# A change to a kernel

A Trainium2 kernel in raw Bass. Each change is traced through the code before it is run; then its result is given, and at the end why.

## The inputs

From the reference program:

~~~python
D_MODEL = 1024
BATCH = 1
SEQ = 1024
DEPTH = 2
N_MIXERS = 2
N_LRU_LAYERS = (DEPTH + N_MIXERS - 1) // N_MIXERS
N_RWKV_LAYERS = DEPTH // N_MIXERS
D_RNN = 1280
LRU_BLOCKS = 10
LRU_BLOCK = D_RNN // LRU_BLOCKS
CONV_WIDTH = 4
LRU_C = 8.0
LRU_MIN_RAD = 0.9
LRU_MAX_RAD = 0.999
RW_HEAD = 64
RW_HEADS = D_MODEL // RW_HEAD
LORA_DECAY = 64
LORA_AAA = 64
LORA_MV = 32
LORA_GATE = 160
N_SHIFT_MIX = 6
RW_GN_EPS = 64e-5
D_FF = ((8 * D_MODEL // 3 + 255) // 256) * 256
D_PLE = 256
RMS_EPS = 1e-6
_first_inputs = first_inputs
_narrow_inputs = first_inputs
DEPTH_2 = 1
CONV_WIDTH_2 = D_MODEL
CONV_SIZE = 31
SSM_WIDTH = D_MODEL // 2
SSM_GROUP = 16
SSM_GROUPS = SSM_WIDTH // SSM_GROUP
SSM_STATE = 64
DT_MIN = 0.001
DT_MAX = 0.1
LN_EPS = 1e-5
IN_SPLITS = (2 * CONV_WIDTH_2, CONV_WIDTH_2, SSM_WIDTH, SSM_WIDTH, D_MODEL, D_MODEL)
IN_WIDTH = sum(IN_SPLITS)
IN_OFFSETS = [int(v) for v in np.cumsum(IN_SPLITS)[:-1]]
_drawn_inputs = setup_inputs
def setup_inputs(seed=0):
    out = dict(first_inputs(seed))
    for name, value in second_inputs(seed + 1).items():
        if name != "x":
            out[name + "_2"] = value
    return out
def setup_inputs(seed=0):
    import zlib
    import numpy as np
    out = dict(_drawn_inputs(seed))
    spreads = {}
    factors = {'conv_b_2': 5.302,
     'conv_ln_gain_2': 3.648,
     'conv_ln_bias_2': 8.0,
     'ssm_lambda_re_2': 64.0,
     'ssm_lambda_im_2': 40.872,
     'ssm_log_dt_2': 44.208,
     'ssm_b_re_2': 57.296,
     'ssm_b_im_2': 58.672,
     'ssm_c_re_2': 58.928,
     'ssm_c_im_2': 56.64,
     'b_ssm_glu_2': 61.1,
     'post_norm_gain_2': 3.592}
    for name, (base, spread) in spreads.items():
        noise = np.random.default_rng([zlib.crc32(name.encode()), seed]).standard_normal(out[name].shape)
        drawn = base * np.exp(spread * noise) if base else spread * noise
        out[name] = jnp.asarray(drawn.astype(out[name].dtype))
    for name, factor in factors.items():
        out[name] = (out[name] * factor).astype(out[name].dtype)
    return out
~~~

## The kernel

This version passes the check below. Parts that the changes do not touch are left out, as marked.

~~~python
import numpy as np
import concourse.bass as bass
from concourse import mybir
from contextlib import ExitStack
P = 128
T = 1024
HALF = 512
D = 1024
DT = D // P
RNN = 1280
RT = RNN // P
FF = 2816
# ... lines 13 to 21 left out
CHUNK = 64
HEAD = 64
# ... lines 24 to 48 left out
    def at(self, n):
        return self.base + n
    def passed(self, n):
        self.base += n
# ... lines 53 to 59 left out
def build(nc, A, out, stop=None, start=None):
# ... lines 61 to 64 left out
    with ctx:
# ... lines 66 to 93 left out
            def at(self, name, shape, dt, kib):
                return nc.alloc_sbuf_tensor_at(name, shape, dt, offset=self.base + int(kib * 1024))
# ... lines 96 to 119 left out
        pc = sb("rw_pc", [P, DT, T // CHUNK])
# ... lines 121 to 126 left out
        def after(name, n):
            s = sig(name)
            return s.sem, s.at(n)
        def tick(name, by=1):
            return sig(name).sem, by
        def passed(counts):
            for name, n in counts.items():
                sig(name).passed(n)
# ... lines 135 to 145 left out
        class Flow:
# ... lines 147 to 193 left out
            def hi(self, act, upto):
                while self.next_hi <= min(upto, len(self.strips) - 1):
# ... lines 196 to 201 left out
                    act.activation(self.slot(whi, n), self.raw[n], ACT.Copy).then_inc(*tick("w_hi"))
# ... lines 203 to 213 left out
            def half(self, turn, h):
                return ps[self.bank_of[turn]][:, h, :]
# ... lines 216 to 250 left out
            def passed(self):
                n, j = len(self.strips), len(self.loads)
                passed({"w_in_0": 16 * ((j + 1) // 2), "w_in_1": 16 * (j // 2), "w_hi": n, "w_lo": n, "w_mm": n})
                passed({f"ps_out_{a}": n for a, n in enumerate(self.uses)})
# ... lines 255 to 403 left out
            def passed(self):
                n = len(self.units)
                passed({f"q_in_{k}": 16 * n for k in range(4)})
                passed({"q_sum": 4 * n, "q_x": n, "q_p": n, "q_u": n, "q_c22": 2 * n, "q_7a": n})
        class FastOperand:
# ... lines 409 to 427 left out
            def high(self, act, i, j):
                act.wait_ge(*{0: after("n_raw", j + 1), 1: after("n_raw", 2 * j + 5), 4: after("n_raw", 2 * j + 6),
                              2: after("n_t", j + 1), 3: after("n_t", 2 * j + 6)}[i])
                act.activation(self.hx[i][:, j, :], self.lr[i][:, j, :], ACT.Copy).then_inc(*tick("n_hi"))
            def high_whole(self, act, i):
                act.wait_ge(*after("n_t", 16 if i == 6 else 20))
                act.activation(self.hx[i][:, :, :], self.lr[i][:, :, :], ACT.Copy).then_inc(*tick("n_hi"))
# ... lines 435 to 497 left out
            def passed(self):
                passed({"n_sq": DT, "n_sum": DT - 1, "n_raw": 12, "n_t": 20, "n_hi": 22, "n_lo": 12, "n_late": 4,
                        "n_norm": 1, "n_rms": 1})
        class LateOperand(FastOperand):
# ... lines 502 to 507 left out
            def high(self, act, i, j):
                act.wait_ge(*{0: after("n_raw", j + 1), 1: after("n_raw", j + 5), 2: after("n_t", j + 1)}[i])
                act.activation(self.hx[i][:, j, :], self.lr[i][:, j, :], ACT.Copy).then_inc(*tick("n_hi"))
            def high_whole(self, act, i):
                act.wait_ge(*(after("n_raw", 12) if i == 4 else after("n_t", {5: 8, 3: 12, 6: 16}[i])))
                act.activation(self.hx[i][:, :, :], self.lr[i][:, :, :], ACT.Copy).then_inc(*tick("n_hi"))
            def kept_first(self, act):
                act.wait_ge(*after("w_mm", self.room + 1))
# ... lines 516 to 523 left out
            def late(self, dve, fast):
                dve.wait_ge(*after("w_mm", self.room + 1))
# ... lines 526 to 544 left out
            def passed(self):
                passed({"n_sq": DT, "n_sum": DT - 1, "n_raw": 12, "n_t": 16, "n_hi": 16, "n_lo": 12, "n_late": 4,
                        "n_norm": 1, "n_rms": 1})
        HX = dram("ffn_x", [len(FAST_GROUPS), 7, P, 4, HALF])
        class FastFeed:
            FIRST = (0, 2, 1, 3, 4, 5, 6)
            def __init__(self, W, l, fast, X, Z, lr, room):
# ... lines 552 to 556 left out
                for g, (at, half) in enumerate(FAST_GROUPS):
                    for j in range(half):
                        i = at + j
                        self.place.append((g, j))
                        first = g == j == 0
# ... lines 562 to 585 left out
            def emit(self, block, tail, ahead=3):
                W, X, Z, fast, lr = self.W, self.X, self.Z, self.fast, self.lr
# ... lines 588 to 652 left out
                def _(act):
# ... lines 654 to 665 left out
                    def high(v, i):
                        act.wait_ge(*after(f"x7_in_{i}", 16 * v))
                        act.activation(part(hx, v, i), part(lr, v, i), ACT.Copy).then_inc(*tick("x7_hi"))
# ... lines 669 to 725 left out
                    act.activation(ph, p, ACT.Copy).then_inc(*tick("p_hi"))
# ... lines 727 to 743 left out
                def _(dve):
# ... lines 745 to 860 left out
                    for m in range(DT):
# ... lines 862 to 866 left out
                        Z.scaled(dve, t, at_gate[m]).then_inc(*W.out(W.turn_of[at_gate[m]]))
# ... lines 868 to 874 left out
            def passed(self):
                n, out = self.inner, self.count - self.inner
                passed({"p_in": 16, "p_hi": 1, "p_lo": 1, "gate_act": DT, "ple_done": DT, "q_g": 2 * n, "q_silu": 2 * n,
                        "q_v": n, "q_h": 2 * n, "q_t": 4 * n, "hx_g": 32 * n, "hx_e": 16 * n, "hx_s": 16 * n,
                        "q_c11": out, "q_efree": out, "q_sfree": out, "x7_hi": 21, "x7_lo": 21})
                passed({f"x7_in_{i}": 48 for i in range(7)})
# ... lines 881 to 916 left out
            def passed(self):
                passed({"tail_sq": DT, "tail_sum": DT - 1, "tail_mean": 1, "tail_r": 1})
        R_ = dram("rwd_r", [DT, P, T])
        PAIRS = T // (2 * CHUNK)
        QD = dram("rw_arbkv", [PAIRS, P, DT, 5, 2 * CHUNK])
# ... lines 922 to 933 left out
        class SsmPrepare:
# ... lines 935 to 996 left out
            def states_out_of(self, act, c):
# ... lines 998 to 1001 left out
                act.activation(self.two[:, :, :].rearrange("p z n -> p (z n)"), W.flat(turn), ACT.Copy).then_inc(*W.out(turn))
# ... lines 1003 to 1020 left out
            def on_vector(self, dve):
# ... lines 1022 to 1123 left out
                def feed(c):
# ... lines 1125 to 1127 left out
                    mul(self.dg[:, :, :], const[0:SSM_H, 0, 0:SSM_H].unsqueeze(1).to_broadcast(dims),
                        self.dd[:, 8 * c:8 * c + 8].unsqueeze(2).to_broadcast(dims))
# ... lines 1130 to 1138 left out
                def turn_table():
                    ch(dve.memset(rot[:, 0, :, 0:1], 1.0))
                    ch(dve.memset(rot[:, 1, :, 0:1], 0.0))
                    for i in range(7):
                        m = 1 << i
                        r = self.tmp[:, 0:SQ * m].rearrange("p (q c) -> p q c", q=SQ)
                        wr, wi = (rp[:, 3 + i, z, :].unsqueeze(2).to_broadcast([P, SQ, m]) for z in range(2))
# ... lines 1146 to 1168 left out
            def passed(self):
                passed({"sp_in": 48, "sp_dt": 1, "sp_angle": 1, "sp_mag": 1, "sp_sin": 2, "sp_chain": self.chain.n, "sp_rot": 1})
                passed({n: SU for n in ("sp_va", "sp_bt_mm", "sp_cq", "sp_gd_mm", "sp_gd")})
                passed({n: 16 * SU for n in ("sp_bt_out", "sp_cq_out", "sp_rot_out", "sp_gd_out")})
                passed({"h_kept": 16 * DT})
# ... lines 1174 to 1180 left out
        class ScanRoom:
            def __init__(self, at):
                self.G = at("sc_G", [P, 4, 2, DT, P], fp32, 32)
                self.Z = at("sc_Z", [P, 2, DT, HEAD], fp32, 64)
                self.ops = at("sc_ops", [P, DT, 5, 2 * CHUNK], fp32, 72)
                self.rt = at("sc_rt", [P, DT, 2 * CHUNK], fp32, 92)
                self.mask = at("sc_mask", [P, 2, CHUNK], fp32, 96)
                self.level = at("sc_level", [P, 5, CHUNK], fp32, 184.75)
                self.first = at("sc_first", [P, CHUNK], fp32, 96.5)
                self.eye = at("sc_eye", [P, CHUNK], fp32, 97)
                self.UV = at("sc_UV", [P, 4, 2, DT, HEAD], fp32, 97.25)
                self.XX = at("sc_XX", [P, 4, DT, CHUNK], fp32, 113.25)
                self.XT = at("sc_XT", [P, 3, 2, DT, CHUNK], fp32, 121.25)
                self.NT = at("sc_NT", [P, 5, DT, CHUNK], fp32, 133.25)
# ... lines 1195 to 1201 stand in the diff
        class TimeMixIn:
            MU = {"r": 0, "w": 1, "k": 2, "v": 3, "a": 4, "g": 5}
            def __init__(self, W, xh, xl, tail, pre, stage, early, late, prepare, last_rv, scan):
                self.W, self.xh, self.xl, self.tail, self.pre, self.stage, self.prepare = W, xh, xl, tail, pre, stage, prepare
# ... lines 1206 to 1208 left out
                self.pex, self.late, self.reset = late
# ... lines 1210 to 1266 left out
            def side(self, pe, m):
# ... lines 1268 to 1273 left out
                for wp, xp in ((whi, xh), (whi, xl), (wlo, xh)):
                    for h in range(2):
                        for j, t in enumerate(turns):
# ... lines 1277 to 1279 left out
                            if j == 0 and h == 1 and wp is wlo:
                                mm.then_inc(*tick("sa_mm"))
# ... lines 1282 to 1324 left out
            def emit(self, block, last_read):
# ... lines 1326 to 1329 left out
                pex, reset = self.pex, self.reset
# ... lines 1331 to 1357 left out
                def _(sp):
# ... lines 1359 to 1390 left out
                    def store_first_pair(m):
                        for i, (name, j) in enumerate((("ks", 0), ("aa", 2), ("rr", 1), ("ab", 3))):
                            sp.wait_ge(*after("op_q", 4 * m + i + 1))
                            src = r_tile(m) if name == "rr" else L[name](m % 2)
                            sp.dma_start(scan.ops[:, m, j, :], src[:, 0:2 * CHUNK]).then_inc(*tick("scan_in_b", 16))
                    def scan_first():
# ... lines 1397 to 1404 left out
                        for k, name in ((0, "scan_in_a"), (4, "scan_in_b")):
                            n = 4 if k == 0 else 2
                            sp.dma_start(scan.ops[:, k:k + n, :, :].rearrange("p m j t -> p (m j t)"),
                                         QD[0, :, k:k + n, :, :].rearrange("p m j t -> p (m j t)")).then_inc(*tick(name, 16))
                        sp.dma_start(scan.ops[:, DT - 2:DT, 4, :], QD[0, :, DT - 2:DT, 4, :]).then_inc(*tick("scan_in_b", 16))
# ... lines 1410 to 1425 left out
                def _(pe):
# ... lines 1427 to 1440 left out
                    def inner(m):
                        self.side(pe, m)
                        pe.wait_ge(*after("op_sq", m + 1))
# ... lines 1444 to 1451 left out
                    def key_sum(m):
                        pe.wait_ge(*after("op_rk", m + 1))
# ... lines 1454 to 1486 left out
                def _(act):
                    def x_high(z, k, src):
                        act.wait_ge(*x_free(z, k))
                        act.activation(xh[:, k, :], src, ACT.Copy).then_inc(*tick("tm_hi"))
# ... lines 1491 to 1509 left out
                    def hidden(j):
                        p = pre[j % 2]
                        act.wait_ge(*after("lora_pre", j + 1))
                        if j == 0:
                            act.activation(p[0:HEAD, :], p[0:HEAD, :], ACT.Tanh).then_inc(*tick("lora_act"))
# ... lines 1515 to 1517 left out
                        act.activation(hid[j][0], p, ACT.Copy).then_inc(*tick("lora_hi"))
                    def put(key, turn, dst):
# ... lines 1520 to 1523 left out
                        act.activation(stage[j % 3], W.flat(turn), ACT.Copy).then_inc(*W.out(turn))
                        act.wait_ge(*W.freed(turn))
                        act.dma_start(dst, in_pairs(stage[j % 3])).then_inc(*tick(f"tm_out_{j % 3}", 16))
                    def put_gate(j):
# ... lines 1528 to 1531 left out
                        act.activation(gates_kept[j], W.flat(turn), ACT.Copy).then_inc(*W.out(turn))
                    def key_out(m):
# ... lines 1534 to 1538 left out
                        act.activation(L["kk"](z), W.flat(turn), ACT.Square, scale=pcol("rw_k_k", m)).then_inc(*tick("op_sq"))
                        if m >= 2:
                            act.wait_ge(*op_free("ks", m))
                        act.activation(L["ks"](z), W.flat(turn), ACT.Copy).then_inc(*W.out(turn))
                        W.hi(act, n + (3 if m < DT - 1 else 2))
                    def gates_out(m):
                        z, n = m % 2, at["sa", m]
                        for name, turn, bias in (("sw", W.turn_of[n], "rw_w0"), ("aa", self.a_turn[m], "rw_a0")):
                            act.wait_ge(*(after("sa_mm", m + 1) if name == "sw" else after("w_mm", n + 1)))
                            if m >= 2:
                                act.wait_ge(*(after("op_rksum", m - 1) if name == "sw" else op_free("aa", m)))
# ... lines 1550 to 1557 left out
                        act.activation(L["ab"](z), L["aa"](z), ACT.Identity, scale=pcol("rw_k_a", m), bias=ka1[:, m:m + 1])\
                           .then_inc(*tick("op_ab"))
                    def powers(m):
# ... lines 1561 to 1563 left out
                        act.wait_ge(*after("op_log", m + 1))
                        act.activation(L["kk"](z), L["kk"](z), ACT.Exp, scale=-0.5).then_inc(*tick("op_root"))
                        act.wait_ge(*after("op_s", m + 1))
                        if m >= 2:
                            act.wait_ge(*after("op_q", 4 * m - 4))
# ... lines 1569 to 1575 stand in the diff
                            W.hi(act, at["sa", m] + (3 if m < DT - 2 else 2))
                    self.first_highs(act, range(3, DT))
                    tail.scalar_root(act)
                    W.hi(act, at_lora[2])
                    moved(0)
# ... lines 1581 to 1640 left out
                def _(dve):
# ... lines 1642 to 1678 left out
                    def run_sums(m):
                        z = m % 2
                        dve.wait_ge(*after("op_n2", m + 1))
# ... lines 1682 to 1686 left out
                        dve.tensor_tensor_scan(out=L["ss"](z), data0=reset, data1=L["sw"](z), initial=0.0,
                                               op0=ALU.mult, op1=ALU.add).then_inc(*tick("op_s"))
                    def before(m):
                        z = m % 2
                        dve.wait_ge(*after("op_ab", m + 1))
                        dve.tensor_tensor(L["ab"](z), L["ab"](z), L["ks"](z), ALU.mult).then_inc(*tick("op_k2"))
                        dve.wait_ge(*after(f"op_r_in_{z}", 16 * (m // 2 + 1)))
                        dve.wait_ge(*after("op_k2", m + 1))
                        dve.wait_ge(*after("op_s", m + 1))
                        dve.scalar_tensor_tensor(out=L["sw"](z), in0=r_tile(m), scalar=pcol("rw_r_k", m), in1=L["ab"](z),
                                                 op0=ALU.mult, op1=ALU.mult).then_inc(*tick("op_rk"))
                    def bonus(m):
                        z, turn = m % 2, self.rk_turn[m]
                        dve.wait_ge(*after("op_rksum", m + 1))
                        dve.wait_ge(*after(f"op_v_in_{z}", 16 * (m // 2 + 1)))
                        dve.tensor_tensor(v_tile(m), W.flat(turn), v_tile(m), ALU.mult).then_inc(*W.out(turn))
                    def finish_keys(m):
                        z = m % 2
                        ks, kk = L["ks"](z), L["kk"](z)
                        dve.wait_ge(*after("op_pi", m + 1))
                        dve.wait_ge(*after("op_rk", m + 1))
# ... lines 1708 to 1711 left out
                        dve.scalar_tensor_tensor(out=by_chunk(ks), in0=by_chunk(kk), scalar=-1.0, in1=pex[:, z, :, 0:CHUNK],
                                                 op0=ALU.mult, op1=ALU.mult).then_inc(*tick("op_q"))
                    def finish_rest(m):
# ... lines 1715 to 1721 left out
                        dve.tensor_tensor(by_chunk(rr), by_chunk(rr), pex[:, z, :, 1:1 + CHUNK], ALU.mult).then_inc(*tick("op_q"))
# ... lines 1723 to 1754 left out
                    dve.memset(pex[:, :, :, 0:1], 1.0).then_inc(*tick("op_consts"))
                    dve.wait_ge(*after("op_consts", 1))
                    dve.memset(reset[:, 0:T:CHUNK], 0.0).then_inc(*tick("op_consts"))
# ... lines 1758 to 1778 left out
                    bonus(DT - 1)
            def passed(self):
                n = len(self.stored)
                passed({f"tm_out_{s}": 16 * ((n - s + 2) // 3) for s in range(3)})
# ... lines 1783 to 1790 stand in the diff
        @stage
        def first_layer():
            PART = (5, 5)
            with ExitStack() as c:
# ... lines 1795 to 1834 left out
                pex = at("op_p", [P, 2, T // CHUNK, 1 + CHUNK], fp32, 136)
# ... lines 1836 to 1841 left out
                X = Operand(W, 0, "norm_mix0", xh, xl, rms[:, 0, :], rms[:, 1, :])
                Y = FastOperand(W, "norm_ffn0", fh, fl, fr, ftmp[:, :], rms[:, 0, :], rms[:, 1, :])
                Z = Operand(W, 1, "norm_ple0", zh, zl, rms[:, 0, :], up[:, :], gate[:, :], rms[:, 1, :])
# ... lines 1845 to 1854 left out
                for j in range(2):
                    first = sum(PART[:j]) * P
                    at_out.append([W.strip(A["hawk_out"][m, :, first:first + PART[j] * P], PART[j]) for m in range(DT)])
                fast = Fast(W, fraw, fe, fs, fh, fl)
                F = FastFeed(W, 0, fast, Y, Z, fr, (p[:, :, :], ph[:, :, :], pl_[:, :, :], gate[:, :], up[:, :], fg))
# ... lines 1860 to 1862 left out
                room = ScanRoom(at)
# ... lines 1864 to 1874 left out
                with nc.Block() as block:
# ... lines 1876 to 1939 left out
                    def _(act):
# ... lines 1941 to 1953 left out
                        def y_high(n):
# ... lines 1955 to 1957 left out
                            act.activation(ys[n][0], raw_y[n], ACT.Copy).then_inc(*tick("y_hi"))
# ... lines 1959 to 2038 left out
                    def _(dve):
# ... lines 2040 to 2082 left out
                        def conv(n):
                            if n > 0:
                                dve.wait_ge(*after("conv", 4 * n))
                            dve.tensor_copy(rec[:, 0:3], col(9, n).to_broadcast([P, 3])).then_inc(*tick("rec_lead"))
# ... lines 2087 to 2168 left out
        @stage
        def rwkv_scan(QD, pc, o, room):
            NC = T // CHUNK
            PAIRS = NC // 2
            LEVELS = 5
# ... lines 2174 to 2180 stand in the diff
            eight = [b.rearrange("p (m t) -> p m t", m=DT) for b in bank]
            four = [b.rearrange("p (m t) -> p m t", m=4) for b in bank]
            paired = [b.rearrange("p (e g t) -> p e g t", e=2, g=4) for b in bank]
            AT, RTS, BT, KT, VT = range(5)
            TURNED = {"B": BT, "K": KT, "V": VT}
            STEPS = ((0, 0), (1, 2), (2, 4), (0, 1), (1, 3))
            def half(e):
                return slice(e * HEAD, (e + 1) * HEAD)
            def by_m(t):
                return t.unsqueeze(1).to_broadcast([P, DT, CHUNK])
# ... lines 2191 to 2196 left out
            def chunk(n):
                return 0 <= n < NC
# ... lines 2199 to 2203 left out
            PERIODS = range(NC + 3)
# ... lines 2205 to 2229 left out
            for n in PERIODS:
                if chunk(n - 3) and n - 3 < NC - 1:
                    claim(("S", n - 3))
                if chunk(n + 1):
                    claim_score(n + 1)
                if chunk(n - 2):
                    claim(("Z", n - 2))
# ... lines 2237 to 2243 left out
            def place(key):
                return 4 + turn[key] % RING
# ... lines 2246 to 2255 left out
                return after(f"ring_{t % RING}", used(t) + incs[t])
            with nc.Block() as block:
                @block.sync
                def _(sp):
# ... lines 2260 to 2285 stand in the diff
                    def score(n):
                        x = ops[:, :, :, (n % 2) * CHUNK:(n % 2 + 1) * CHUNK]
                        for h in range(2):
                            if n < 2:
# ... lines 2290 to 2297 left out
                            for m in range(4 * h, 4 * h + 4):
                                for z, src in enumerate((BT, KT)):
                                    for e in range(2):
                                        r = half(1 - e if z == 0 else e)
                                        mm = pe.matmul(four[place(("score", n, h, e))][r, m - 4 * h, :].rearrange("p (j t) -> p j t", j=2),
                                                       x[half(e), m, src, :], x[half(e), m, AT:RTS + 1, :],
                                                       start=True, stop=True)
                            mm.then_inc(*tick("pe_score"))
                    def in_time(p, name):
# ... lines 2307 to 2311 left out
                        for m in range(DT):
                            for e in range(2):
                                mm = pe.transpose(eight[place(("time", p, name, e))][:, m, :],
                                                  ops[half(e), m, TURNED[name], :], seye[half(e), :])
                        mm.then_inc(*tick("pe_time"))
                    def grow(w):
                        cw, lw = w
                        iw = order[w]
                        if lw == 0:
                            pe.wait_ge(*after("sc_turned", 2 * cw + 2))
# ... lines 2322 to 2328 left out
                    def spread(x):
# ... lines 2330 to 2334 left out
                        for m in range(DT):
                            for e in range(2):
                                mx = pe.matmul(part_of_tile(eight[2 + ix % 2][half(e), m, :], lx, 1), Wt[lx][half(e), m, :],
                                               part_of_tile(XX[half(e), cx % 4, m, :], lx, 1), start=True, stop=True)
                        mx.then_inc(*tick("pe_XX"))
                    def inverse(w, x):
                        if w is not None:
                            grow(w)
# ... lines 2343 to 2361 stand in the diff
                        pe.wait_ge(*gone(("Z", n)))
                        enter(pe, ("U", n))
                        for m in range(DT):
                            for e in range(2):
                                mm = pe.matmul(eight[place(("U", n))][half(1 - e), m, :], XX[half(e), n % 4, m, :], Z[half(e), n % 2, m, :],
                                               start=True, stop=True)
                        mm.then_inc(*tick("pe_U"))
                    def state(n):
                        pe.wait_ge(*gone(("U", n)))
                        pe.wait_ge(*gone(("time", n // 2, "B", 1)))
# ... lines 2372 to 2388 stand in the diff
                        pe.wait_ge(*gone(("U", n)))
                        for m in range(DT):
                            for e in range(2):
                                mm = pe.matmul(eight[place(("y", n))][half(e), m, :], UV[:, n % 4, e, m, :],
                                               G[:, n % 4, e, m, CHUNK:2 * CHUNK], start=False, stop=(m == DT - 1), skip_group_check=True)
                        mm.then_inc(*tick("pe_y"))
                    score(0)
                    in_time(0, "K")
                    for n in PERIODS:
                        inverse(step(n, 0), before(n, 0))
                        if chunk(n - 3):
                            if n - 3 < NC - 1:
# ... lines 2401 to 2419 left out
                def _(act):
                    def w_out(w):
# ... lines 2422 to 2428 left out
                        for q in range(2):
                            for e in range(2):
                                act.activation(part_of_two(Wt[l][half(e), q:DT:2, :], l), part_of_two(paired[i % 2][half(q), e, :, :], l),
                                               ACT.Copy).then_inc(*tick("sc_W"))
                    def to_xx(n):
# ... lines 2434 to 2436 left out
                        for e in range(2):
                            act.activation(XX[half(e), n % 4, :, :], G[half(1 - e), n % 4, e, :, 0:CHUNK], ACT.Copy).then_inc(*tick("sc_raw"))
                    def to_gx(n):
# ... lines 2440 to 2443 left out
                        for e in range(2):
                            act.activation(Gx[n % 4][half(1 - e), :, :], G[half(1 - e), n % 4, e, :, 0:CHUNK], ACT.Copy).then_inc(*tick("sc_raw"))
                    def time_out(p, name, e, a):
                        dst = UV if name == "V" else BK
                        act.wait_ge(*after("pe_time", 3 * p + 1 + ("K", "B", "V").index(name)))
                        if p >= 2:
                            act.wait_ge(*(after("pe_y", 2 * p - 2) if name == "V" else after("pe_S", 2 * p - 3 + a)))
                        act.activation(dst[half(1 - e if name == "B" else e), (2 * p + a) % 4, e, :, :],
                                       eight[place(("time", p, name, e))][half(a), :, :], ACT.Copy).then_inc(*out(("time", p, name, e)))
                    def z_out(n):
                        act.wait_ge(*after("pe_Z", n + 1))
                        if n == 0:
                            act.wait_ge(*after("op_out_ab_0", 0))
                        act.activation(Z[:, n % 2, :, :], eight[place(("Z", n))], ACT.Copy).then_inc(*out(("Z", n)))
# ... lines 2458 to 2461 left out
                    def y_out(n):
                        act.wait_ge(*after("pe_y", n + 1))
                        act.activation(o[:, :, n * CHUNK:(n + 1) * CHUNK], eight[place(("y", n))], ACT.Copy).then_inc(*out(("y", n)))
# ... lines 2465 to 2502 left out
                def _(pl):
# ... lines 2504 to 2506 left out
                    def begin(n):
                        x = XX[:, n % 4, :, :]
                        pl.wait_ge(*after("sc_raw", 4 * n + 2))
                        pl.tensor_tensor(x, x, by_m(sfirst[:, :]), ALU.mult).then_inc(*tick("sc_first"))
                        pl.wait_ge(*after("sc_first", n + 1))
                        pl.tensor_tensor(x, x, by_m(seye[:, :]), ALU.add).then_inc(*tick("sc_eye_added"))
                    def level(w):
# ... lines 2514 to 2517 left out
                        pl.wait_ge(*after("sc_raw", 4 * n + 4))
                        if i >= NTS:
                            pl.wait_ge(*after("pe_W", i - NTS + 1))
                        pl.tensor_tensor(NT[:, i % NTS, :, :], Gx[n % 4], by_m(slevel[:, l, :]), ALU.mult)\
# ... lines 2522 to 2526 left out
                    for n in PERIODS:
                        for j in range(5):
                            level(step(n, j))
# ... lines 2530 to 2535 left out
                def _(dve):
                    def score_out(n):
# ... lines 2538 to 2540 left out
                        for h in range(2):
                            dve.wait_ge(*after("pe_score", 2 * n + h + 1))
                            if n >= 4 and h == 0:
                                dve.wait_ge(*after("pe_y", n - 3))
                            for e in range(2):
                                dve.tensor_tensor(G[:, n % 4, e, 4 * h:4 * h + 4, :], four[place(("score", n, h, e))],
                                                  smask[:, :, :].rearrange("p a t -> p (a t)").unsqueeze(1).to_broadcast([P, 4, P]),
# ... lines 2548 to 2552 left out
                    def turned(n):
# ... lines 2554 to 2556 left out
                        turn_over(n, "sc_turned")
                    def x_out(x):
# ... lines 2559 to 2566 left out
                        dve.tensor_tensor(mine, part(eight[2 + k % 2], l, 1), mine, ALU.add).then_inc(*tick("sc_XX"))
# ... lines 2568 to 2570 left out
                    def u_out(n):
                        dve.wait_ge(*after("pe_U", n + 1))
                        dve.tensor_copy(UV[half(0), n % 4, 1, :, :], eight[place(("U", n))][half(0), :, :]).then_inc(*out(("U", n)))
                    def state_out(n):
                        a = n % 2
                        dve.wait_ge(*after("pe_S", n + 1))
# ... lines 2577 to 2585 stand in the diff
                    score_out(0)
                    turned(0)
                    for n in PERIODS:
                        x_out(before(n, 0))
                        if chunk(n - 3) and n - 3 < NC - 1:
# ... lines 2591 to 2594 left out
                        x_out(before(n, 2))
                        x_out(before(n, 3))
                        if chunk(n + 1):
                            turned(n + 1)
                        x_out(before(n, 4))
# ... lines 2600 to 2606 stand in the diff
            passed({n: len(order) for n in ("pe_W", "pe_XX", "sc_NT", "sc_XX")})
            passed({"sc_W": 4 * len(order), "sc_clear": 1})
            passed({n: NC for n in ("sc_first", "sc_eye_added", "pe_Z", "pe_U", "pe_ys", "pe_y", "sc_S")})
            passed({"pe_S": NC - 1})
        class TimeMixOut:
# ... lines 2612 to 2619 left out
            def emit(self, block, Y, fast):
# ... lines 2621 to 2679 left out
                def _(act):
# ... lines 2681 to 2695 left out
                    def high(k):
                        act.wait_ge(*after("ro_gated", k + 1))
                        act.activation(self.hi[:, k, :], o[:, k, :], ACT.Copy).then_inc(*tick("ro_hi"))
# ... lines 2699 to 2783 left out
            def passed(self):
                passed({n: DT for n in ("ro_sum", "ro_sq", "ro_var", "ro_root", "ro_n", "ro_b", "ro_gated", "ro_hi", "ro_lo")})
                passed({f"ro_bn_in_{k}": 16 * ((DT - k + 2) // 3) for k in range(3)})
                passed({"h_back_a": 16 * 6, "h_back_b": 16 * 2})
# ... lines 2788 to 2836 left out
            def passed(self):
                passed({"tail_sq": 2 * DT, "tail_sum": 2 * DT - 2, "tail_mean": 2, "tail_r": 2, "tail_g2": 2, "tail_weight": 1})
        ZC, GC, GS, XD = (dram(f"hyd_{n}", [DT, P, T]) for n in ("zc", "gc", "gs", "x"))
        U_, ZS = (dram(f"hyd_{n}", [SU, P, T]) for n in ("u", "zs"))
        class HybridIn:
# ... lines 2842 to 2864 left out
            def emit(self, block, last_read):
# ... lines 2866 to 2926 left out
                def _(act):
# ... lines 2928 to 2935 left out
                    for m in range(DT):
                        act.wait_ge(*after("x12", m + 1))
                        act.activation(xh[:, m, :], tmp[m % 2], ACT.Copy).then_inc(*tick("x12_hi"))
# ... lines 2939 to 3064 left out
            def passed(self):
                passed({"x12": DT, "x12_hi": DT, "x12_lo": DT, "x_done": DT, "gain": 1, "cu_lead": 1,
                        "taps": (TAPS + 1) * DT, "ln_total": DT - 1, "ln_mean": 1, "ln_c": DT - 1, "ln_sq": DT,
                        "ln_squares": DT - 1, "ln_var": 1, "ln_root": 1, "ln_n": 4})
                passed({"sr_in": 16 * SU, "sb_in": 16 * SU, "su_in": 16 * SU})
                passed({f"x_out_{m}": 16 for m in range(DT)})
                passed({f"hy_out_{s}": 4 * len(self.stored) for s in range(4)})
        @stage
        def second_layer():
            with ExitStack() as c:
# ... lines 3075 to 3107 left out
                X = LateOperand(W, "norm_ffn1", fh, fl, fr, None, rms[:, 0, :], rms[:, 1, :])
                Z = Operand(W, 0, "norm_ple1", zh, zl, rms[:, 0, :], up[:, :], gate[:, :], rms[:, 1, :])
# ... lines 3110 to 3131 left out
        def hybrid():
            with ExitStack() as c:
# ... lines 3134 to 3157 left out
                with nc.Block() as block:
# ... lines 3159 to 3237 left out
                    def _(act):
# ... lines 3239 to 3246 left out
                        def y_high(m):
                            act.wait_ge(*after("glu_z", m + 1))
                            act.wait_ge(*after("w_mm", at_glu[-1] + 1))
                            act.activation(yh[:, m, :], y[:, m, :], ACT.Copy).then_inc(*tick("y_hi"))
                        def c_high(k):
                            act.wait_ge(*after("ln_y", k + 1))
                            act.activation(ch[:, k, :], H[:, k, :], ACT.Copy).then_inc(*tick("c_hi"))
# ... lines 3254 to 3270 left out
                        for m in range(DT):
                            W.hi(act, at_so[m] + 2)
                            act.wait_ge(*after("co_added", m + 1))
                            act.activation(mh[:, m, :], H[:, m, :], ACT.Copy).then_inc(*tick("m_hi"))
# ... lines 3275 to 3373 left out
        class SsmTail:
# ... lines 3375 to 3383 left out
            def high(self, act, m, y):
                act.wait_ge(*after("sy_t", m + 1))
                act.activation(self.yh[:, m, :], y[:, m, :], ACT.Copy).then_inc(*tick("y_hi"))
# ... lines 3387 to 3392 left out
        def ssm(block, at, early, y, tail):
# ... lines 3394 to 3420 left out
            def _(pe):
# ... lines 3422 to 3446 left out
                def place(k, g):
                    return ps[3 - k % 2][:, g % 2, (g // 2) * P:(g // 2 + 1) * P]
# ... lines 3449 to 3502 left out
            def _(act):
                def turned(k):
                    act.wait_ge(*after("pe_ut", k + 1))
                    act.activation(ut[:, 8 * k:8 * k + 8, :].rearrange("p g c -> p (g c)"), flat[1], ACT.Copy).then_inc(*tick("su_t"))
                def states(k):
# ... lines 3508 to 3510 left out
                    act.activation(b[:, k % 2, :, :, :].rearrange("p z q c -> p (z q c)"), flat[2], ACT.Copy).then_inc(*tick("sb_b"))
                def chunks(k):
# ... lines 3513 to 3515 left out
                    act.activation(uc[:, k % 2, :, :, :].rearrange("p g j h -> p j g h"),
                                   flat[0].rearrange("p (j g h) -> p j g h", j=SC, g=8), ACT.Copy).then_inc(*tick("su_c"))
# ... lines 3518 to 3618 left out
def laid_out(v):
# ... lines 3620 to 3635 left out
    first = np.concatenate([v["rw_w1"][0], v["rw_a1"][0], padded(np.concatenate([g1, g1[:, P:], g1[:, P:]], 1), D, 2 * P)], 1)
# ... lines 3637 to 3673 left out
~~~

## The check

Each version is built for the chip and then run in the instruction-level simulator with its race detector on. The run must end, and the outputs must be finite and agree with the reference within bounds. A version can fail by a data race, a semaphore race, a deadlock, NaN or inf, wrong values, a read of memory that it has not written, or a refusal by the build. The simulator fills memory that was never written with NaN and refuses most reads of bytes that still belong to an earlier tile.

## Change 1, to the kernel above

~~~diff
--- before.py
+++ after.py
@@ -1195,7 +1195,6 @@
                 self.Wt = [at(f"sc_Wt{l}", [P, DT, CHUNK], fp32, k) for l, k in enumerate((144.25, 146.25, 150.25, 68, 70))]
                 self.grown = at("sc_grown", [P, DT, HEAD], fp32, 148.25)
                 self.BK = at("sc_BK", [P, 4, 2, DT, HEAD], fp32, 152.25)
-                self.at = at("sc_at", [P, DT, 2 * CHUNK], fp32, 172.25)
                 self.S = at("sc_S", [P, 2, DT, HEAD], fp32, 176.25)
                 early, late = at("sc_Gx", [P, 2, DT, CHUNK], fp32, 180.25), at("sc_Gy", [P, 2, DT, CHUNK], fp32, 168.25)
                 self.Gx = [early[:, 0, :, :], early[:, 1, :, :], late[:, 0, :, :], late[:, 1, :, :]]
@@ -1569,7 +1568,9 @@
                         act.activation(pex[:, z, :, 1:1 + CHUNK], by_chunk(L["ss"](z)), ACT.Exp, scale=-DECAY).then_inc(*tick("op_p"))
                         act.wait_ge(*after("op_p", m + 1))
                         act.activation(L["ss"](z), L["ss"](z), ACT.Exp, scale=DECAY).then_inc(*tick("op_pi"))
-                        act.activation(pc[:, m, :], pex[:, z, :, CHUNK], ACT.Copy).then_inc(*tick("op_pc"))
+                        for e in range(2):
+                            act.activation(pc[(1 - e) * HEAD:(2 - e) * HEAD, m, :], pex[e * HEAD:(e + 1) * HEAD, z, :, CHUNK], ACT.Copy)\
+                               .then_inc(*tick("op_pc"))
                         if m == DT - 1:
                             put_gate(1)
                         if m < DT - 1:
@@ -1783,8 +1784,9 @@
                 passed({"tm_x": DT, "tm_hi": 4 * DT, "tm_lo": 4 * DT, "mx_t": 3 * DT, "mx_x": 3 * DT, "x_free": 3 * (DT - 1),
                         "lora_act": 3, "lora_pre": 3, "lora_hi": 3, "lora_lo": 3, "w_scaled": 6, "tm_lead": 1, "op_consts": 3, "mu1": 2,
                         "op_q": 4 * DT, "g_mm": 6, "g_low": 2})
-                passed({n: DT for n in ("sa_mm", "op_sq", "op_ab", "op_s", "op_p", "op_pi", "op_pc", "op_k2", "op_rk", "op_n2", "op_rksum",
+                passed({n: DT for n in ("sa_mm", "op_sq", "op_ab", "op_s", "op_p", "op_pi", "op_k2", "op_rk", "op_n2", "op_rksum",
                                         "op_log", "op_root", "op_kk", "op_b")})
+                passed({"op_pc": 2 * DT})
                 passed({f"op_{n}_in_{z}": 16 * DT // 2 for n in "rv" for z in range(2)})
                 passed({f"op_out_{n}_{z}": 16 * DT // 2 for n in ("rr", "ks", "aa", "ab", "vv") for z in range(2)})
                 passed({"op_out_rr_0": 16})
@@ -2174,7 +2176,7 @@
             RING = 4
             NTS = 5
             TURNS = 3
-            smask, slevel, sfirst, seye, ops, rt, at = room.mask, room.level, room.first, room.eye, room.ops, room.rt, room.at
+            smask, slevel, sfirst, seye, ops, rt = room.mask, room.level, room.first, room.eye, room.ops, room.rt
             G, BK, UV, XX, XT, Gx, NT, Wt, Z, S, grown = (room.G, room.BK, room.UV, room.XX, room.XT, room.Gx, room.NT, room.Wt, room.Z,
                                                            room.S, room.grown)
             bank = [ps[b // 2][:, b % 2, :] for b in range(8)]
@@ -2260,26 +2262,28 @@
                     def load(p, first, count, name, guard):
                         sp.wait_ge(*guard)
                         sp.dma_start(ops[:, :, first:first + count, :], QD[p, :, :, first:first + count, :]).then_inc(*tick(name, 16))
-                    def load_a(p):
-                        if p >= 1:
-                            sp.wait_ge(*after("pe_Z", 2 * p))
-                        sp.dma_start(at[:, :, :], QD[p, :, :, AT, :]).then_inc(*tick("at_in", 16))
+                    def load_a(n):
+                        sp.wait_ge(*after("sc_raw", 4 * n + 4))
+                        for e in range(2):
+                            sp.dma_start(G[half(1 - e), n % 4, e, :, 0:CHUNK], QD[n // 2, half(e), :, AT, (n % 2) * CHUNK:(n % 2 + 1) * CHUNK])\
+                              .then_inc(*tick(f"at_in_{n % 4}", 16))
                     def load_r(p):
                         if p >= 1:
                             sp.wait_ge(*after("pe_ys", 2 * p))
-                        sp.dma_start(rt[:, :, :], QD[p, :, :, RTS, :]).then_inc(*tick("rt_in", 16))
+                        for e in range(2):
+                            sp.dma_start(rt[half(1 - e), :, :], QD[p, half(e), :, RTS, :]).then_inc(*tick("rt_in", 16))
                     room.store_last(sp)
                     for name in KEPT[0:10]:
                         sp.wait_ge(*after(name, 0))
-                    load_a(0)
                     load_r(0)
                     for p in range(PAIRS):
                         if p + 1 < PAIRS:
                             load(p + 1, AT, 2, "ops_in_ar", after("pe_score", 4 * p + 4))
                             load(p + 1, BT, 2, "ops_in_bk", after("pe_time", 3 * p + 2))
                             load(p + 1, VT, 1, "ops_in_v", after("pe_time", 3 * p + 3))
+                        load_a(2 * p)
+                        load_a(2 * p + 1)
                         if p >= 1:
-                            load_a(p)
                             load_r(p)
                 @block.tensor
                 def _(pe):
@@ -2343,19 +2347,15 @@
                         if x is not None:
                             spread(x)
                     def zed(n):
-                        a = n % 2
                         pe.wait_ge(*gone(("score", n, 1, 1)))
                         pe.wait_ge(*gone(("time", n // 2, "V", 1)))
-                        pe.wait_ge(*after("at_in", 16 * (n // 2 + 1)))
-                        pe.wait_ge(*after("sc_S", n + 1))
+                        pe.wait_ge(*after(f"at_in_{n % 4}", 32 * (n // 4 + 1)))
+                        pe.wait_ge(*after("sc_SU", 2 * n + 2))
                         enter(pe, ("Z", n))
                         for m in range(DT):
                             for e in range(2):
-                                pe.matmul(eight[place(("Z", n))][half(e), m, :], G[half(e), n % 4, e, m, 0:CHUNK], UV[half(e), n % 4, e, m, :],
-                                          start=True, stop=False)
-                            for e in range(2):
-                                mm = pe.matmul(eight[place(("Z", n))][half(e), m, :], at[half(e), m, a * CHUNK:(a + 1) * CHUNK], S[half(e), a, m, :],
-                                               start=False, stop=True)
+                                mm = pe.matmul(eight[place(("Z", n))][half(e), m, :], G[:, n % 4, e, m, 0:CHUNK], UV[:, n % 4, e, m, :],
+                                               start=True, stop=True)
                         mm.then_inc(*tick("pe_Z"))
                     def u_step(n):
                         pe.wait_ge(*after("sc_XX", order[n, LEVELS - 1] + 1))
@@ -2372,17 +2372,18 @@
                         enter(pe, ("S", n))
                         for m in range(DT):
                             for e in range(2):
-                                mm = pe.matmul(eight[place(("S", n))][half(e), m, :], BK[:, n % 4, e, m, :], UV[:, n % 4, e, m, :],
+                                mm = pe.matmul(eight[place(("S", n))][half(1 - e), m, :], BK[:, n % 4, e, m, :], UV[:, n % 4, e, m, :],
                                                start=True, stop=True)
                         mm.then_inc(*tick("pe_S"))
                     def out_of_state(n):
                         a = n % 2
                         enter(pe, ("y", n))
-                        pe.wait_ge(*after("rt_in", 16 * (n // 2 + 1)))
+                        pe.wait_ge(*after("rt_in", 32 * (n // 2 + 1)))
                         pe.wait_ge(*after("sc_S", n + 1))
                         for m in range(DT):
                             for e in range(2):
-                                mm = pe.matmul(eight[place(("y", n))][half(e), m, :], S[half(e), a, m, :], rt[half(e), m, a * CHUNK:(a + 1) * CHUNK],
+                                mm = pe.matmul(eight[place(("y", n))][half(e), m, :], S[half(1 - e), a, m, :],
+                                               rt[half(1 - e), m, a * CHUNK:(a + 1) * CHUNK],
                                                start=(m == 0), stop=False, skip_group_check=True)
                         mm.then_inc(*tick("pe_ys"))
                     def out_of_scores(n):
@@ -2577,9 +2578,16 @@
                         dve.wait_ge(*after("sc_S", n + 1))
                         dve.tensor_tensor(grown[:, :, :], eight[place(("S", n))], S[:, a, :, :], ALU.add).then_inc(*out(("S", n)))
                         dve.wait_ge(*gone(("S", n)))
+                        if n >= 3:
+                            dve.wait_ge(*after("pe_y", n - 2))
+                        for e in range(2):
+                            dve.tensor_tensor(UV[half(1 - e), (n + 1) % 4, e, :, :], grown[half(1 - e), :, :],
+                                              pc[half(1 - e), :, n:n + 1].to_broadcast([HEAD, DT, HEAD]), ALU.mult).then_inc(*tick("sc_SU"))
                         dve.tensor_tensor(S[:, 1 - a, :, :], grown[:, :, :], pc[:, :, n:n + 1].to_broadcast([P, DT, HEAD]), ALU.mult)\
                            .then_inc(*tick("sc_S"))
                     dve.memset(S[:, 0, :, :], 0.0).then_inc(*tick("sc_S"))
+                    for e in range(2):
+                        dve.memset(UV[half(1 - e), 0, e, :, :], 0.0).then_inc(*tick("sc_SU"))
                     dve.memset(XT[:, :, :, :, :], 0.0).then_inc(*tick("sc_clear"))
                     dve.wait_ge(*after("sc_clear", 1))
                     dve.wait_ge(*after("sc_const", 64))
@@ -2600,7 +2608,8 @@
                         if chunk(n - 2):
                             u_out(n - 2)
             passed({"sc_const": 64, "scan_in_a": 16, "scan_in_b": 144})
-            passed({"at_in": 16 * PAIRS, "rt_in": 16 * PAIRS, "pe_score": 2 * NC, "pe_time": 3 * PAIRS, "sc_raw": 4 * NC, "sc_turned": 2 * NC,
+            passed({f"at_in_{k}": 32 * ((NC - k + 3) // 4) for k in range(4)})
+            passed({"rt_in": 32 * PAIRS, "sc_SU": 2 * NC, "pe_score": 2 * NC, "pe_time": 3 * PAIRS, "sc_raw": 4 * NC, "sc_turned": 2 * NC,
                     "sc_XT": 2 * len(turned_order), "sc_zero": LEVELS})
             passed({n: 16 * (PAIRS - 1) for n in ("ops_in_ar", "ops_in_bk", "ops_in_v")})
             passed({f"ring_{b}": sum(incs[b::RING]) for b in range(RING)})
~~~

### Trace

1. The hunks, in order.
- ScanRoom drops `sc_at` (172.25 KiB).
- `powers` writes `pc` with its halves swapped, in two activations, so `op_pc` rises twice per m. `passed` sets `op_pc` to 2*DT.
- `rwkv_scan` unpacks no `at`.
- Sync: `load_a(n)` is now per chunk. It writes A^T into `G[half(1 - e), n % 4, e, :, 0:CHUNK]` on `at_in_{n%4}`. `load_r` swaps halves and gives 32 per pair, and the issue order changes.
- PE: `zed` is one 128-row matmul per (m, e). `state` writes half(1-e). `out_of_state` reads half(1-e) of S and rt.
- DVE: `state_out` adds two writes into `UV[half(1 - e), (n + 1) % 4, e]` on `sc_SU`, and two memsets fill UV slot 0.
- The scan's `passed` counts change.

2. Algebra of `zed`. `score` puts K·A at half(e) (z=1, r=e) and B·A at half(1-e) (z=0). V is stored by `time_out` at half(e) of `UV[..., e]`, and U later at half(1-e), for example `UV[half(0), n % 4, 1]`. With A^T in half(1-e) of G and the state in half(1-e) of UV, the 128-row product is K·A with V plus A with the state. That equals the two old matmuls. Output stays 64 columns per m at half(e), with start and stop both True, so no accumulation bit matters.

3. State in swapped halves. `state` writes head e to half(1-e); `grown` adds S elementwise, so S is also swapped. The factor is `pc[(1-e)*64:(2-e)*64] = pex[e*64:(e+1)*64]`, head e's decay at half(1-e), shape [64,16] on both sides. `out_of_state` contracts S[half(1-e)] with rt[half(1-e)], and `load_r` fills that half from QD half(e). Output is at half(e). All starts are 0 or 64. The values agree.

4. Who still reads the B·A part of G when the DMA overwrites it? `to_xx(n)` and `to_gx(n)` each copy it in two activations, four `sc_raw` ticks per chunk. `begin` waits 4n+2 and `level` 4n+4, which fixes xx before gx. `load_a(n)` waits 4n+4: 4 for n=0, 32 for n=7, 64 for n=15. `out_of_scores` reads only columns CHUNK:2*CHUNK. The lines of `turn_over` are left out; nothing printed shows it reading G.

5. The next owner of the slot: `score_out(n)` for n>=4 waits `pe_y` n-3, meaning y(n-4) is complete. PE matmuls complete in order and zed(n-4) precedes it, so its read is over. zed(n-4) had itself waited for the DMA. The write after DMA is ordered.

6. `at_in` counts. Each chunk gives 2×16=32 on `at_in_{n%4}`; zed(0) waits 32, zed(4) 64, zed(15) 128. Two DMAs share the semaphore, but only their full sum is awaited. Can chunk n+4's increments meet zed(n)'s wait? load_a(n+4) needs sc_raw of n+4, hence score_out(n+4), hence y(n), hence zed(n) past its wait. The case is excluded. `passed`: (16-k+3)//4 is 4 for k=0..3, so 128 each.

7. `rt_in`: pair p waits 32(p+1). load_r(p) waits `pe_ys` 2p, so both users of pair p-1 have finished. Total 32*8=256, as in `passed`.

8. Does the sync queue stall? Iteration p issues ops for p+1, then A for 2p and 2p+1, then rt. For p=0 the guards are pe_score 4, pe_time 2 and 3, then sc_raw 4 and 8. zed(0) runs in period 2 and already needs V of pair 0, so pe_time 3 comes earlier. score(1) comes in period 0. For p=3: load_a(6) and load_a(7) follow load_r(2), which waits pe_ys 4, out_of_state(3), period 5. zed(6) is in period 8. zed(5)'s operand was issued in iteration 2 before load_r(2). Raw copies of chunk 7 need y(3), from period 6, while rt of pair 3 is needed by out_of_state(6) in period 8. The last trip needs sc_raw 64 and no later load. No cycle.

9. UV state writes. state_out(n) writes slot (n+1)%4, last used by chunk n-3. For n>=3 it waits pe_y n-2, so y(n-3) is done; state(n-3) finished when state_out(n-3) waited on pe_S. For n=0,1,2 the slots are 1,2,3, unused before. ACT's V writes go to half(e), disjoint partitions. y(n-3) runs about three periods before state_out(n), so the new wait closes no cycle.

10. Reads and overwrites by U. zed(n) waits sc_SU 2n+2: 2 from the memsets at n=0, 16 at n=7 after state_out(6), 32 at n=15 after state_out(14). The total is 2+30=2*NC. u_out(n) overwrites the same bytes after pe_U, which follows zed(n) on PE.

11. `grown`: the new DVE reads follow the wait on `gone(("S", n))`, which covers its write. The next write of grown waits pe_S n+2, and PE reached that only past zed(n+1)'s wait on sc_SU. It is ordered without relying on DVE issue order. The inputs grown and pc both start at half(1-e), so the two-quadrant hazard in the Trainium skill's VectorE page does not arise.

12. The memsets of UV slot 0 (97.25 to 101.25 KiB) come at block start, while stores named in KEPT may still be reading. Does a store source lie there? The layout of those tiles is left out. ACT's time_out writes V into the same columns for p=0 with only pe_time as a guard, earlier than Z, which does carry a guard on `op_out_ab_0`. Slot 0's columns therefore appear free of pending sources, though an indirect order through the V load cannot be excluded.

13. `op_pc`: the pex copy follows the wait on op_p m+1. No printed line waits on op_pc; consumers of pc are in the scan block. No printed use of the removed `at` or `at_in` remains. QD reads by load_a still come after the KEPT waits. DMA shapes are [64,8,64] on both sides, with 256-byte runs.

14. The riskiest new access is the DMA into G over the raw scores; `sp.wait_ge(*after("sc_raw", 4 * n + 4))` closes it. Second is the early UV memset, resting on unseen placement. Every count and half traced agrees, so the forecast is a pass, with a race as the remaining risk.

Verdict before the run: it passes the check (chance of passing: 83 in 100).

### Result

The version passed the check. It also gave the right result on a Trainium2 chip.

## Why change 1 passed

A near version failed with a semaphore race:

~~~text
SemaphoreRace: PE (I-13311) waits for semaphore $148 signal48 >= 54, which can be met by SP (I-12738) (incremented it to 38), SP (I-12739) (incremented it to 54) and also by SP (I-12741) (incremented it to 70), SP (I-12742) (incremented it to 86): on hardware the wait may pass after either.
~~~

From that version to this one:

~~~diff
--- before.py
+++ after.py
@@ -2267,5 +2267,5 @@
                         for e in range(2):
                             sp.dma_start(G[half(1 - e), n % 4, e, :, 0:CHUNK], QD[n // 2, half(e), :, AT, (n % 2) * CHUNK:(n % 2 + 1) * CHUNK])\
-                              .then_inc(*tick("at_in", 16))
+                              .then_inc(*tick(f"at_in_{n % 4}", 16))
                     def load_r(p):
                         if p >= 1:
@@ -2350,5 +2350,5 @@
                         pe.wait_ge(*gone(("score", n, 1, 1)))
                         pe.wait_ge(*gone(("time", n // 2, "V", 1)))
-                        pe.wait_ge(*after("at_in", 32 * (n + 1)))
+                        pe.wait_ge(*after(f"at_in_{n % 4}", 32 * (n // 4 + 1)))
                         pe.wait_ge(*after("sc_SU", 2 * n + 2))
                         enter(pe, ("Z", n))
@@ -2609,5 +2609,6 @@
                             u_out(n - 2)
             passed({"sc_const": 64, "scan_in_a": 16, "scan_in_b": 144})
-            passed({"at_in": 32 * NC, "rt_in": 32 * PAIRS, "sc_SU": 2 * NC, "pe_score": 2 * NC, "pe_time": 3 * PAIRS, "sc_raw": 4 * NC, "sc_turned": 2 * NC,
+            passed({f"at_in_{k}": 32 * ((NC - k + 3) // 4) for k in range(4)})
+            passed({"rt_in": 32 * PAIRS, "sc_SU": 2 * NC, "pe_score": 2 * NC, "pe_time": 3 * PAIRS, "sc_raw": 4 * NC, "sc_turned": 2 * NC,
                     "sc_XT": 2 * len(turned_order), "sc_zero": LEVELS})
             passed({n: 16 * (PAIRS - 1) for n in ("ops_in_ar", "ops_in_bk", "ops_in_v")})
~~~

Each chunk's operand comes by two DMAs of 16, and `zed(n)` must see both. The most fragile point is the completion count, because `load_a(n)` waits only for `sc_raw` 4n + 4 and can run ahead of `zed`.

The near version ticked one `at_in`. The message fits a base of 22: the two DMAs that reach 38 and 54 are likely chunk 0's, those that reach 70 and 86 chunk 1's, and the wait for 54 is `zed(0)`. Nothing makes chunk 1's DMAs wait for `zed(0)` or for chunk 0's DMAs, so their early engine increments could fill the count while chunk 0's bytes are missing. The Trainium skill's DMA page states this for two DMAs in flight on one semaphore; the message states the checker's rule.

Here `tick(f"at_in_{n % 4}", 16)` and the wait for `32 * (n // 4 + 1)` separate the four chunks. The next user, `load_a(n + 4)`, needs the raw copies of chunk n+4. Those follow `score_out(n + 4)`, which waits for `pe_y` n+1, hence for y(n), issued on PE after `zed(n)` has passed. The same chain orders the reuse of the G slot, and `sc_raw` 4n + 4 keeps the DMA off scores still being copied. The decided rule: increments of a later transfer must not be able to reach a counter before its earlier wait has passed, unless they are ordered after the increments that the wait counts.

The trace in hindsight. The forecast was right. Step 6 decided it: it asked whether chunk n+4's increments can meet `zed(n)`'s wait, and closed that through `sc_raw`, `score_out` and y(n). Recounted: 32 for `zed(0)`, 64 for `zed(4)`, 128 for `zed(15)`, `sc_SU` 32, `rt_in` 256. Step 4 rested partly on the left-out `turn_over`, step 8 on left-out period bodies, and step 12 on tile placement that is not printed. The checked run settles the doubt in step 12 about the early memset of UV slot 0, as far as the race detector sees.

To carry over. When one load per pair becomes one load per chunk on a shared semaphore, check whether the next chunk's DMA can be issued before the earlier wait passes, with nothing ordering it after the DMAs that the wait counts. With rotated semaphores, trace the chain from that wait, or from the DMAs it counts, to the next DMA on the same one.
